# A change to a kernel

A Trainium2 kernel in raw Bass. Each change is traced through the code before it is run; then its result is given, and at the end why.

## The inputs

From the reference program:

~~~python
D_MODEL = 1024
BATCH = 1
SEQ = 256
DEPTH = 2
N_MIXERS = 2
HEAD_DIM = 64
N_HEADS = D_MODEL // HEAD_DIM
MIX_WIDTH = N_HEADS * HEAD_DIM
N_KV_A = max(1, N_HEADS // 8)
N_KV_B = max(1, N_HEADS // 4)
WINDOW = 128
MOBA_BLOCK = 256
MOBA_TOPK = 3
MOBA_Q_CHUNK = 16
ROPE_THETA = 10000.0
NORM_EPS = 1e-5
NEG = -1e30
N_LAYERS_A = (DEPTH + 1) // 2
N_LAYERS_B = DEPTH // 2
IN_A = 2 * MIX_WIDTH + 2 * N_KV_A * HEAD_DIM
IN_B = 2 * MIX_WIDTH + 2 * N_KV_B * HEAD_DIM
N_ATTN_HEADS = 8
N_KV_HEADS = 2
GQA_GROUP = N_ATTN_HEADS // N_KV_HEADS
ATTN_WIDTH = N_ATTN_HEADS * HEAD_DIM
KV_WIDTH = N_KV_HEADS * HEAD_DIM
ROPE_DIM = HEAD_DIM // 4
ROPE_THETA_2 = 500000.0
DILATED_PATTERNS = ((128, 1), (512, 4), (2048, 16))
ATTN_BLOCK = 128
SSM_HEAD_DIM = 64
SSM_HEADS = 16
SSM_INNER = SSM_HEADS * SSM_HEAD_DIM
SSM_GROUPS = 2
D_STATE = 128
CONV_WIDTH = 4
CHUNK = 128
CONV_CH = SSM_INNER + 2 * SSM_GROUPS * D_STATE
MIX_WIDTH_2 = ATTN_WIDTH + SSM_INNER
Q_END = ATTN_WIDTH
def setup_inputs(seed=0):
    out = dict(first_inputs(seed))
    for name, value in second_inputs(seed + 1).items():
        if name != "x":
            out[name + "_2"] = value
    return out
def setup_inputs(seed=0):
    import zlib
    import numpy as np
    out = dict(_drawn_inputs(seed))
    spreads = {}
    factors = {'norm_g': 4.859,
     'conv_b_2': 4.152,
     'ssm_norm_2': 2.849,
     'norm_ffn_2': 3.151,
     'final_norm_2': 2.86}
    for name, (base, spread) in spreads.items():
        noise = np.random.default_rng([zlib.crc32(name.encode()), seed]).standard_normal(out[name].shape)
        drawn = base * np.exp(spread * noise) if base else spread * noise
        out[name] = __import__('jax').numpy.asarray(drawn.astype(out[name].dtype))
    for name, factor in factors.items():
        out[name] = (out[name] * factor).astype(out[name].dtype)
    return out
~~~

## The kernel

This version passes the check below. Parts that the changes do not touch are left out, as marked.

~~~python
import math
from contextlib import ExitStack
import numpy as np
import concourse.bass as bass
from concourse import mybir
F32 = mybir.dt.float32
F32R = mybir.dt.float32r
BF16 = mybir.dt.bfloat16
I32 = mybir.dt.int32
ALU = mybir.AluOpType
ACT = mybir.ActivationFunctionType
AXX = mybir.AxisListType.X
S, D, P = 256, 1024, 128
M = S // P
KD = D // P
HD = 64
NEG = -1e30
EPS = 1e-5
SCALE = HD ** -0.5
FF = 2816
KF = FF // P
UPW = 256
NUP = FF // UPW
SSM = 1024
CONV = SSM + 512
NST = 128
SH = 16
NCT = CONV // P
RAW, SPLIT = 3, 3
SETUP_AT = 15
POOL_SPLITS = 6
POOL_BOTH = (2, 3)
AHEAD = 2
CH = 8 * 272
NSCR = 4
QC = 3 * P
C_ID, C_U, C_CT = 0, P, 2 * P
C_COS, C_SIN, C_INV = C_CT + QC, C_CT + QC + 2 * HD, C_CT + QC + 4 * HD
C_KEEP = C_INV + 8
C_MASK = C_KEEP
C_SEL = C_MASK + 3 * QC + P
C_ALL = C_SEL + 32
M_SCAN, M_SEL = 3 * QC, 3 * QC + P
# ... lines 44 to 81 left out
        self.kind, self.i = kind, i
        self.loads, self.outs, self.needs, self.size = loads, outs, needs, size
        self.first, self.last = first, last
        self.buf, self.before, self.src, self.dst, self.k0 = buf, before, src, dst, k0
        self.bank, self.banks, self.obank, self.block = bank, banks, obank, block
        self.m, self.n, self.u, self.g, self.j, self.t, self.q, self.mg = m, n, u, g, j, t, q, mg
        self.gain, self.added, self.of, self.what, self.rstd = gain, added, of, what, rstd
        self.att, self.head, self.pair, self.half, self.p, self.pv = att, head, pair, half, p, pv
        self.oev, self.den, self.es, self.z = oev, den, es, z
        self.nkv, self.dt, self.kind_of, self.ev, self.rope = nkv, dt, kind_of, ev, rope
        self.layer, self.conv, self.soft, self.sums = layer, conv, soft, sums
        self.xback, self.bback, self.state, self.decay = xback, bback, state, decay
class Bank:
    def __init__(self, at, before):
        self.at, self.before, self.freed = at, before, None
class Schedule:
    def __init__(self):
        self.steps, self.count, self.blocks, self.banks = [], {}, [], []
        self.parts, self.quarters, self.gains = 0, [], []
        self.soon, self.filled, self.added, self.turned, self.oturned = [], {}, {}, {}, {}
        self.pool_splits = []
        self.heads, self.loaded, self.mult_flips, self.plain_flips = 0, 0, 0, 0
    def step(self, kind, **of):
        s = Step(kind, self.count.get(kind, 0), **of)
        self.count[kind] = s.i + 1
        self.steps.append(s)
        return s
    def bank(self):
        n = len(self.banks)
        b = Bank(n % NSCR, self.banks[n - NSCR] if n >= NSCR else None)
        assert b.before is None or b.before.freed is not None, "a bank is taken before it is freed"
        self.banks.append(b)
        return b
    def block(self, width):
        g = len(self.blocks)
        b = {"pair": g % 2, "width": width, "before": self.blocks[g - 2] if g >= 2 else None,
             "evac": [None, None], "ready": [None, None]}
        self.blocks.append(b)
        return b
    def goes_on(self, work=()):
        if self.soon:
            self.soon.pop(0)()
        for f in work:
            f()
    def chunk(self, loads, outs, needs, first, last, beside=()):
        order = [(b, wd, ts, m) for b, wd, ts in outs for m in range(M)]
        s = self.step("chunk", loads=loads, outs=order, needs=needs, first=first, last=last,
                      size=sum(x[0] for x in loads))
        self.goes_on(beside)
        assert self.step("rest", of=s).i == s.i
        if last:
            for b, _, _, m in order[:-1]:
                self.parts += 1
                b["ready"][m] = ("part", self.parts)
            order[-1][0]["ready"][M - 1] = ("chunk_tensor", s.i + 1)
        return s
    def quarter(self, kind, **of):
        n = len(self.quarters)
        s = self.step(kind, buf=n % 2, before=self.quarters[n - 2] if n >= 2 else None, **of)
        self.quarters.append(None)
        return s
    def turn(self, src, dst, k0, m):
        b = self.bank()
        s = self.step("turn", src=src, dst=dst, k0=k0, m=m, bank=b)
        b.freed = (s, "vector")
        self.quarters[self.quarters.index(None)] = s
        return s
    def gain(self, src):
        if src is not None:
            self.loaded += 1
        g = {"src": src, "i": len(self.gains), "loaded": self.loaded, "users": [], "made": None}
        self.gains.append(g)
        return g
def attention(sc, n):
    a = sc.att
    if 2 <= n <= a["heads"] + 1:
        b = sc.bank()
        s = sc.step("flip", head=n - 2, att=a, bank=b, p=a["base"] + n - 2,
                    n=len(a["flip"]) + (sc.mult_flips if a["kind"] == "h" else sc.plain_flips))
        b.freed = (s, "vector" if a["kind"] == "h" else "scalar")
        a["flip"].append(s)
    if n < a["heads"]:
        b = sc.bank()
        s = sc.step("scores", head=n, att=a, bank=b, p=a["base"] + n)
        b.freed = (s, "scalar")
        a["scores"].append(s)
    if 3 <= n <= a["heads"] + 2:
        head = n - 3
        if head % 2 == 0:
            a["obank"] = sc.bank()
        s = sc.step("pv", head=head, att=a, bank=a["obank"], p=a["base"] + head)
        a["pv"].append(s)
        if head % 2 == 1:
            o = sc.step("oev", att=a, pair=head // 2, bank=a["obank"], pv=s)
            a["obank"].freed = (o, "scalar")
            a["oev"].append(o)
def add(sc, block, n, m):
    block["evac"][m] = sc.added[n, m] = sc.step("added", n=n, m=m, block=block)
def times_gain(sc, n, m):
    gain = sc.gain_now
    s = sc.quarter("gained", n=n, m=m, gain=gain, added=sc.added.get((n, m)))
    gain["users"].append(s)
    sc.filled[n, m] = s
def turn_x(sc, n, *ms):
    for m in ms or range(M):
        sc.turned[n, m] = sc.turn(sc.filled[n, m], "x", 4 * n, m)
def squares(sc, n):
    for m in range(M):
        sc.step("square", n=n, m=m, added=sc.added.get((n, m)))
def factor(sc, what):
    a = sc.step("meansq", what=what, of=sc.count["square"])
    sc.rstd = sc.step("newton", what=what, before=a)
def norm_goes_on(sc, mid):
    def second_half():
        turn_x(sc, 1, 0)
        squares(sc, 0)
        if mid:
            squares(sc, 1)
            factor(sc, "first")
    def factors():
        turn_x(sc, 1, 1)
        if mid:
            normed_residual(sc)
            squares(sc, 0)
            squares(sc, 1)
            factor(sc, "both")
        else:
            squares(sc, 1)
            factor(sc, "h")
    sc.soon += [second_half, factors]
def normed_residual(sc):
    for m in range(M):
        s = sc.step("final", m=m, rstd=sc.rstd)
        for n in range(2):
            sc.added[n, m] = s
def project_chunk(sc, w, cols, ks, block, first, last, beside=(), then=()):
    src = [(len(ks) * cw, (w, c0, cw, ks)) for c0, cw in cols]
    width = sum(cw for _, cw in cols)
    outs = [(block, width, [("x", k, i * width) for i, k in enumerate(ks)])]
    need = [[sc.turned[n, m] for n in range(2) if 4 * n in ks] for m in range(M)]
    sc.chunk(src, outs, need, first, last, beside)
    sc.goes_on(then)
def halves(sc, w, cols, a=(), b=(), c=()):
    blk = sc.block(sum(cw for _, cw in cols))
    project_chunk(sc, w, cols, [0, 1, 2, 3], blk, True, False, a, b)
    project_chunk(sc, w, cols, [4, 5, 6, 7], blk, False, True, c)
    return blk
def out_product(sc, w, kt, beside, mid=False):
    bs = [sc.block(512), sc.block(512)]
    c = 0
    for k0 in range(0, kt, 4):
        ks = list(range(k0, k0 + 4))
        end = k0 + 4 == kt
        for n in range(2):
            need = [[sc.oturned[k0 // 4, m]] for m in range(M)]
            def begin(n=n):
                if n == 0:
                    add(sc, bs[0], 0, 0)
                    times_gain(sc, 0, 0)
                else:
                    turn_x(sc, 0, 0)
                    add(sc, bs[1], 1, 0)
                    times_gain(sc, 1, 0)
            between, after = beside.get(c, ((), ()))
            if end:
                between = list(between) + [begin]
            sc.chunk([(4 * 512, (w, n * 512, 512, ks))],
                     [(bs[n], 512, [("o", k, i * 512) for i, k in enumerate(ks)])],
                     need, k0 == 0, end, between)
            sc.goes_on(after)
            c += 1
            if end:
                if n:
                    turn_x(sc, 0, 1)
                add(sc, bs[n], n, 1)
                times_gain(sc, n, 1)
    norm_goes_on(sc, mid)
def evacs(sc, b, kind, **of):
    for m in range(M):
        b["evac"][m] = sc.step(kind, m=m, block=b, rstd=sc.rstd, **of)
    return b["evac"][1]
def turn_keys(sc, a, kr):
    for t in range(a["nkv"] // 2):
        bk = sc.bank()
        s = sc.step("turn_k", t=t, rope=kr, bank=bk)
        bk.freed = (s, "scalar")
        a["tk"].append(s)
def turn_queries(sc, a, j, rq):
    for t in range(2):
        bk = sc.bank()
        s = sc.step("turn_q", j=j, t=t, rope=rq, bank=bk)
        bk.freed = (s, "scalar")
        a["tq"].append(s)
def fill_gates(sc, a, half, z):
    es = sc.step("sink", att=a, half=half) if a["kind"] == "a" else None
    den = sc.step("den", att=a, half=half, es=es, oev=a["oev"][4 * half + 3])
    a["gates"][half] = [sc.quarter("gate" if half and not m else "pool_gate", att=a, half=half, m=m, z=z, den=den) for m in range(M)]
def turn_gates(sc, a, half, *ms):
    for m in ms or range(M):
        sc.oturned[half, m] = sc.turn(a["gates"][half][m], "o", 4 * half, m)
def new_attention(sc, which, heads, nkv):
    if sc.heads:
        count_flips(sc)
    a = sc.att = {"kind": which, "heads": heads, "nkv": nkv, "scores": [], "flip": [], "pv": [], "oev": [],
                  "base": sc.heads, "tk": [], "tq": [], "gates": {}}
    sc.heads += heads
    return a
def count_flips(sc):
    if sc.att["kind"] == "h":
        sc.mult_flips += len(sc.att["flip"])
    else:
        sc.plain_flips += len(sc.att["flip"])
def mixer_ab(sc, which, w_in, w_out, nkv, mid=False):
    kvw = nkv * HD
    a = new_attention(sc, which, 16, nkv)
    def att(*ns):
        return [lambda n=n: attention(sc, n) for n in ns]
    kv = [(D, 2 * kvw)]
    b = halves(sc, w_in, [(0, 512)])
    ev = evacs(sc, b, "ev_q", j=0, kind_of=which)
    rq0 = sc.step("pool_rope" if nkv > 2 else "rope_q", j=0, kind_of=which, ev=ev)
    if nkv == 2:
        b = sc.block(2 * kvw)
        project_chunk(sc, w_in, kv, list(range(KD)), b, True, True)
    else:
        b = halves(sc, w_in, kv)
    ev = evacs(sc, b, "ev_kv", nkv=nkv, dt=None)
    kr = sc.step("rope_k", nkv=nkv, kind_of=which, ev=ev)
    if sc.heads == 16:
        bk = sc.bank()
        s = sc.step("taps", bank=bk)
        bk.freed = (s, "scalar")
    b = halves(sc, w_in, [(512, 512)], (), [lambda: turn_queries(sc, a, 0, rq0)], [lambda: turn_keys(sc, a, kr)])
    ev = evacs(sc, b, "ev_q", j=1, kind_of=which)
    rq1 = sc.step("pool_rope", j=1, kind_of=which, ev=ev)
    sc.goes_on(att(0))
    def queries():
        turn_queries(sc, a, 1, rq1)
        if mid:
            sc.step("mid_load", before=a["tq"][-1])
    b = halves(sc, w_in, [(D + 2 * kvw, 512)], att(1, 2), att(3, 4), [queries] + att(5, 6))
    za = evacs(sc, b, "ev_z", j=0, kind_of=which)
    sc.goes_on(att(7, 8))
    if mid:
        sc.gain_now = sc.gain(None)
        sc.gain_now["made"] = sc.step("mid_gain")
    b = halves(sc, w_in, [(D + 2 * kvw + 512, 512)], att(9, 10) + [lambda: fill_gates(sc, a, 0, za)], att(11, 12),
               att(13, 14))
    sc.goes_on([lambda: turn_gates(sc, a, 0)] + att(15, 16))
    zb = evacs(sc, b, "ev_z", j=1, kind_of=which)
    out_product(sc, w_out, KD, {
        0: (att(17), att(18) + [lambda: fill_gates(sc, a, 1, zb)]),
        1: ([lambda: turn_gates(sc, a, 1, 0)], [lambda: turn_gates(sc, a, 1, 1)])}, mid)
def hybrid(sc, layer, w, last_gain):
    a = new_attention(sc, "h", 8, 2)
    w_in, q0, kv0, z0, x0, dt0 = w["in"], 0, 512, 768, 1792, 3328
    scan = {}
    def att(*ns):
        return [lambda n=n: attention(sc, n) for n in ns]
    def conv(j, u):
        bk = sc.bank()
        s = sc.step("conv", j=j, u=u, bank=bk, ev=scan["ev", j], layer=layer,
                    conv=scan["silu", j - 1] if j else None)
        bk.freed = (s, "vector")
        scan["conv", j] = s
    def conv_silu(j):
        scan["silu", j] = sc.step("conv_silu", j=j, layer=layer, conv=scan["conv", j])
    def evac_x(b, j):
        scan["ev", j] = evacs(sc, b, "ev_x", j=j, conv=scan["conv", j - 1] if j else None)
    def back(j):
        b1, b2 = sc.bank(), sc.bank()
        s = sc.step("xback", j=j, banks=(b1, b2), conv=scan["silu", j + 1], sums=scan["sums"])
        b1.freed = b2.freed = (s, "scalar")
        scan["xback", j] = s
    def bback():
        b1, b2 = sc.bank(), sc.bank()
        s = sc.step("bback", banks=(b1, b2), conv=scan["silu", 0])
        b1.freed = b2.freed = (s, "scalar")
        scan["bback"] = s
    def sums():
        bk = sc.bank()
        scan["sums"] = sc.step("sums", bank=bk, before=scan["soft3"])
        bk.freed = (scan["sums"], "vector")
    def decay(g, m, i):
        bk = sc.bank()
        s = sc.step("decay", q=i, mg=(m, g), bank=bk, sums=scan["sums"], bback=scan["bback"])
        bk.freed = (s, "scalar")
        scan["decay", g, m, i] = s
    def state(g):
        bk = sc.bank()
        s = sc.step("state", g=g, bank=bk, xback=scan["xback", g], bback=scan["bback"])
        bk.freed = (s, "scalar")
        scan["state", g] = s
    def scanned(g, m):
        yb = sc.bank()
        for i in range(2):
            last = sc.step("diag", q=i, m=m, g=g, bank=yb, decay=scan["decay", g, m, i], xback=scan["xback", g])
        ob = None
        if m == 1:
            ob = sc.bank()
            last = sc.step("off", g=g, bank=ob, state=scan["state", g])
        y = sc.step("join", m=m, g=g, bank=yb, obank=ob, last=last, z=scan["z", g], xback=scan["xback", g])
        yb.freed = (y, "vector")
        if ob:
            ob.freed = (y, "vector")
    def group_norm(g):
        ra = sc.step("meansq", what="y", g=g, of=sc.count["join"])
        rb = sc.step("newton", what="y", g=g, before=ra)
        scan["y", g] = []
        for m in range(M):
            s = sc.quarter("ynorm", m=m, g=g, rstd=rb, gain=scan["gain"])
            scan["gain"]["users"].append(s)
            scan["y", g].append(s)
    def turn_y(g, *ms):
        for m in ms or range(M):
            sc.oturned[1 + g, m] = sc.turn(scan["y", g][m], "o", 4 + 4 * g, m)
    def do(f, *x):
        return [lambda: f(*x)]
    b = halves(sc, w_in, [(q0, 512)])
    ev = evacs(sc, b, "ev_q", j=0, kind_of="h")
    rq = sc.step("rope_q", j=0, kind_of="h", ev=ev)
    b = sc.block(272)
    project_chunk(sc, w_in, [(kv0, 256), (dt0, 16)], list(range(8)), b, True, True)
    ev = evacs(sc, b, "ev_kv", nkv=2, dt=layer)
    kr = sc.step("rope_k", nkv=2, kind_of="h", ev=ev)
    def soft(n):
        before = scan.get(f"soft{n - 1}")
        scan[f"soft{n}"] = sc.step(f"soft{n}", layer=layer, ev=ev, before=before)
    b = halves(sc, w_in, [(x0 + SSM, 512)], do(turn_queries, sc, a, 0, rq) + do(soft, 1),
               do(turn_keys, sc, a, kr) + do(soft, 2), att(0) + do(soft, 3))
    evac_x(b, 0)
    sc.goes_on(att(1))
    next_chunk = sc.count["chunk"]
    for i in range(POOL_SPLITS):
        if i in POOL_BOTH:
            sc.pool_splits.append((next_chunk + i, 0))
        sc.pool_splits.append((next_chunk + i, 1))
    b = halves(sc, w_in, [(x0, 512)], att(2) + do(sums), do(conv, 0, 0) + att(3), att(4) + do(conv, 0, 1))
    evac_x(b, 1)
    sc.goes_on(att(5))
    b = halves(sc, w_in, [(x0 + 512, 512)], do(conv_silu, 0) + att(6), do(conv, 1, 0) + att(7), att(8) + do(conv, 1, 1))
    evac_x(b, 2)
    sc.goes_on(att(9))
    scan["gain"] = sc.gain(("ssm_norm", layer))
    b = halves(sc, w_in, [(z0, 512)], do(conv_silu, 1) + att(10) + do(fill_gates, sc, a, 0, None), do(conv, 2, 0) + do(bback),
               do(back, 0) + do(conv, 2, 1))
    scan["z", 0] = evacs(sc, b, "ev_z", j=0, kind_of="h")
    sc.goes_on(do(conv_silu, 2) + do(turn_gates, sc, a, 0))
    b = halves(sc, w_in, [(z0 + 512, 512)], do(decay, 0, 0, 0) + do(decay, 0, 0, 1) + do(state, 0),
               do(back, 1) + do(scanned, 0, 0), do(decay, 0, 1, 0) + do(decay, 0, 1, 1))
    scan["z", 1] = evacs(sc, b, "ev_z", j=1, kind_of="h")
    sc.goes_on(do(scanned, 0, 1) + do(group_norm, 0))
    def next_gain():
        sc.gain_now = sc.gain(("norm_ffn", layer))
    out_product(sc, w["out"], 12, {
        0: (do(decay, 1, 0, 0) + do(state, 1), do(decay, 1, 0, 1)),
        1: (do(scanned, 1, 0) + do(turn_y, 0, 0), do(turn_y, 0, 1) + do(decay, 1, 1, 0) + do(decay, 1, 1, 1)),
        2: (do(scanned, 1, 1) + do(group_norm, 1) + do(next_gain), ()),
        3: (do(turn_y, 1, 0), do(turn_y, 1, 1))})
    pend = None
    hturn = []
    for u in range(NUP):
        b = sc.block(2 * UPW)
        for half in range(2):
            ks = list(range(4 * half, 4 * half + 4))
            sc.chunk([(4 * UPW, (w["gate"], u * UPW, UPW, ks)), (4 * UPW, (w["up"], u * UPW, UPW, ks))],
                     [(b, 2 * UPW, [("x", k, i * 2 * UPW) for i, k in enumerate(ks)])],
                     [[sc.turned[half, m]] for m in range(M)], half == 0, half == 1)
            sc.goes_on()
            if half == 0 and pend is not None:
                hturn.append(sc.turn(pend, "h", 2 * pend.u, 0))
                pend = None
        pend = sc.quarter("ev_up", u=u, block=b, rstd=sc.rstd)
        b["evac"] = [pend, pend]
    sc.gain_now = sc.gain(last_gain)
    b0, b1 = sc.block(512), sc.block(512)
    for j in range(KF // 2):
        if j == 1:
            hturn.append(sc.turn(pend, "h", 2 * pend.u, 0))
        def first_block_ends():
            for m in range(M):
                add(sc, b0, 0, m)
            for m in range(M):
                if layer == 0:
                    times_gain(sc, 0, m)
# ... lines 467 to 488 left out
    sc = Schedule()
    sc.gain_now = sc.gain(("norm_g", 0))
# ... lines 491 to 497 left out
    sc.gain_now = sc.gain(("norm_g", 1))
# ... lines 499 to 503 left out
def due(s):
    if s.kind == "begin":
        return [(0, 0), (0, 1)]
    if s.i < 2:
        return {("chunk", 0): [(1, 0), (1, 1)], ("rest", 0): [(2, 0)],
                ("chunk", 1): [(2, 1), (3, 0)], ("rest", 1): [(3, 1)]}[s.kind, s.i]
    return [(s.i + AHEAD, 0 if s.kind == "chunk" else 1)]
def half_of(c, half):
    return slice(half * c.size // 2, (half + 1) * c.size // 2)
PARTS = {
# ... lines 514 to 518 left out
    "scores": ("tensor", "vector", "scalar"), "flip": ("tensor", "scalar", "vector"), "pv": ("tensor",),
    "oev": ("scalar",), "sink": ("vector", "scalar"), "den": ("vector",), "gate": ("vector",), "pool_gate": ("gpsimd",), "pool_rope": ("gpsimd",),
    "soft1": ("vector", "scalar"), "soft2": ("vector", "scalar"), "soft3": ("vector",),
    "sums": ("tensor", "vector", "scalar"), "conv": ("tensor", "scalar", "vector"), "conv_silu": ("scalar",),
    "bback": ("tensor", "scalar"), "xback": ("tensor", "scalar", "gpsimd"), "state": ("tensor", "scalar"),
# ... lines 524 to 527 left out
def build(nc, t):
    def w3(ap):
        return ap.rearrange("(k p) n -> p k n", p=P)
# ... lines 531 to 533 left out
    sc = build_schedule(w)
# ... lines 535 to 538 left out
    def at(name, shape, dt, where=None):
        size = math.prod(shape[1:]) * (2 if dt == BF16 else 4)
        size = -(-size // 32) * 32
        if where is None:
            where = place[0]
            place[0] += size
        else:
            at.end = max(at.end, where + size)
        return nc.alloc_sbuf_tensor_at(name, shape, dt, offset=where), where + size
    def keep(name, shape, dt=F32):
        return at(name, shape, dt)[0]
# ... lines 550 to 559 left out
    masks = keep("masks", [P, 3 * QC + P + 32], BF16)
    csum = keep("csum", [P, P], BF16)
    identb = keep("identb", [P, P], BF16)
# ... lines 563 to 583 left out
    base = place[0]
# ... lines 585 to 598 left out
        def put(name, shape, dt=F32, where=None):
            x, e = at(f"{tag}_{name}", shape, dt, p[0] if where is None else where)
            b[name + "_at"] = (p[0] if where is None else where)
            if where is None:
                p[0] = e
            b[name] = x
            return e
        nkv, heads = (2, 8) if hybrid_ else (4, 16)
# ... lines 607 to 658 left out
    psum = [nc.alloc_psum_tensor(f"bank{i}", [P, 512], F32) for i in range(8)]
    sem = {}
    for kind, who in PARTS.items():
        for e in who:
            sem[kind, e] = nc.alloc_semaphore(f"{kind}_{e}")
    raw_in = [nc.alloc_semaphore(f"raw_in{i}") for i in range(RAW)]
    part_done = nc.alloc_semaphore("part_done")
    x_in = nc.alloc_semaphore("x_in")
    const_in = nc.alloc_semaphore("const_in")
    masks_in = nc.alloc_semaphore("masks_in")
    sinks_in = nc.alloc_semaphore("sinks_in")
    small_in = nc.alloc_semaphore("small_in")
    mid_in = nc.alloc_semaphore("mid_in")
    x_first = [nc.alloc_semaphore(f"x_first{m}") for m in range(M)]
    raw_first = nc.alloc_semaphore("raw_first")
    gain_in = nc.alloc_semaphore("gain_in")
    setup_dve = nc.alloc_semaphore("setup_vector")
    setup_act = nc.alloc_semaphore("setup_scalar")
    out_done = [nc.alloc_semaphore(f"out_done{m}") for m in range(M)]
    chain = {e: nc.alloc_semaphore(f"chain_{e}") for e in ("vector", "scalar", "gpsimd")}
    links = {"vector": 0, "scalar": 0, "gpsimd": 0}
    def ended(eng, step, who):
        eng.wait_ge(sem[step.kind, who], step.i + 1)
    def freed(eng, bank):
        if bank.before is not None:
            step, who = bank.before.freed
            if step.kind == "flip":
                eng.wait_ge(sem["flip", who], step.n + 1)
            else:
                ended(eng, step, who)
        return psum[4 + bank.at]
    def ready(eng, block, m):
        name, v = block["ready"][m]
        eng.wait_ge(part_done if name == "part" else sem["chunk", "tensor"], v)
        return psum[2 * block["pair"] + m]
    def link(eng, who, ins):
        links[who] += 1
        ins.then_inc(chain[who], 1)
        eng.wait_ge(chain[who], links[who])
    def split_done(eng, i, half):
        if (i, half) in sc.pool_splits:
            eng.wait_ge(sem["chunk", "gpsimd"], sc.pool_splits.index((i, half)) + 1)
        else:
            eng.wait_ge(sem["chunk", "vector"], 2 * i + half + 1 - sum(x < (i, half) for x in sc.pool_splits))
    def split_low(engine, c, half):
        r, cols = c.i % SPLIT, half_of(c, half)
        return engine.tensor_tensor(lo[r][:, cols], raw[c.i % RAW][:, cols], hi[r][:, cols].bitcast(F32),
                                    ALU.subtract)
    def norm_parts(s):
        if s.what == "y":
            g = slice(2 * s.g, 2 * s.g + 2)
            return rmy[:, 0, g], rmy[:, 1, g], rmy[:, 2, g], newt[:, 1 + s.g, :]
        return sumsq, rms[:, 0, :], rms[:, 2 if s.what == "first" else 1, :], newt[:, 0, :]
    def spread(ap, shape):
        return ap.broadcast_to(shape)
# ... lines 714 to 717 left out
    NSMALL = 6
# ... lines 719 to 763 left out
    def _(pe):
        def transpose(out, in_):
            return nc.tensor.transpose(out, in_, ident)
        pe.wait_ge(const_in, 16)
        for s in sc.steps:
# ... lines 769 to 808 left out
            elif s.kind == "turn_k":
                B = A if s.rope.kind_of != "h" else Hb
                ended(pe, s.rope, "vector")
                bank = freed(pe, s.bank)
                for g in range(2):
                    for m in range(M):
                        kd = B["kdup"][:, m, 2 * s.t + g, :, :].rearrange("p a d -> p (a d)")
                        last = transpose(bank[:, (2 * g + m) * P:(2 * g + m + 1) * P], kd)
                last.then_inc(sem["turn_k", "tensor"], 1)
            elif s.kind == "turn_q":
                B = A if s.rope.kind_of != "h" else Hb
                ended(pe, s.rope, PARTS[s.rope.kind][-1])
                bank = freed(pe, s.bank)
                for g in range(2):
                    for m in range(M):
                        c0 = s.j * 512 + (2 * s.t + g) * P
                        last = transpose(bank[:, (2 * g + m) * P:(2 * g + m + 1) * P], B["q"][:, m, c0:c0 + P])
                last.then_inc(sem["turn_q", "tensor"], 1)
            elif s.kind == "scores":
                a, hd = s.att, s.head
                B = Hb if a["kind"] == "h" else A
                kv = hd // (a["heads"] // a["nkv"])
                ended(pe, a["tk"][-1], "scalar")
                ended(pe, a["tq"][hd // 4], "scalar")
                bank = freed(pe, s.bank)
                mk = {"a": 0, "b": 1, "h": 2}[a["kind"]]
                nc.tensor.matmul(bank[:, 0:QC], identb[:, :], masks[:, mk * QC:(mk + 1) * QC], start=True, stop=False)
                r = 64 * (hd % 2)
                q, k = B["qT"], B["kT"]
                nc.tensor.matmul(bank[:, 0:P], q[r:r + 64, hd // 2, 0:P], k[r:r + 64, kv, 0:P], start=False, stop=False)
                nc.tensor.matmul(bank[:, P:QC], q[r:r + 64, hd // 2, P:S], k[r:r + 64, kv, 0:S],
                                 start=False, stop=True).then_inc(sem["scores", "tensor"], 1)
            elif s.kind == "flip":
                a = s.att
                B = Hb if a["kind"] == "h" else A
                ended(pe, a["scores"][s.head], "scalar")
                bank = freed(pe, s.bank)
                pr = B[f"prob{s.p % 2}"]
                for i in range(3):
                    last = transpose(bank[:, i * P:(i + 1) * P], pr[:, i * P:(i + 1) * P])
                last.then_inc(sem["flip", "tensor"], 1)
            elif s.kind == "pv":
                a, hd = s.att, s.head
                B = Hb if a["kind"] == "h" else A
                kv = hd // (a["heads"] // a["nkv"])
                pe.wait_ge(sem["flip", "vector" if a["kind"] == "h" else "scalar"], a["flip"][hd].n + 1)
                bank = freed(pe, s.bank) if hd % 2 == 0 else psum[4 + s.bank.at]
                pt, v = B[f"probT{s.p % 2}"], B["v1"]
                W1 = HD + 1
                c0 = (hd % 2) * 2 * W1
                nc.tensor.matmul(bank[:, c0:c0 + W1], pt[:, 0:P], v[:, 0, kv, :], start=True, stop=True)
                nc.tensor.matmul(bank[:, c0 + W1:c0 + 2 * W1], pt[:, P:2 * P], v[:, 0, kv, :], start=True, stop=False)
                nc.tensor.matmul(bank[:, c0 + W1:c0 + 2 * W1], pt[:, 2 * P:QC], v[:, 1, kv, :],
                                 start=False, stop=True).then_inc(sem["pv", "tensor"], 1)
            elif s.kind == "sums":
                ended(pe, s.before, "vector")
                bank = freed(pe, s.bank)
                da = Hb["da"][:, 0, :]
                nc.tensor.matmul(bank[:, 0:32], upper, da, start=True, stop=True)
                nc.tensor.matmul(bank[:, 32:64], ones[:, :], da, start=True, stop=True)
                nc.tensor.matmul(bank[0:96, 64:64 + P], Hb["da"][:, :, :].rearrange("p a s -> p (a s)"), upper,
                                 start=True, stop=True).then_inc(sem["sums", "tensor"], 1)
            elif s.kind == "conv":
                ended(pe, s.ev, "scalar")
                bank = freed(pe, s.bank)
                for i in range(2):
                    for m in range(M):
                        c0 = (2 * s.u + i) * P
                        last = transpose(bank[:, (2 * i + m) * P:(2 * i + m + 1) * P], Hb["xin"][:, m, c0:c0 + P])
                last.then_inc(sem["conv", "tensor"], 1)
            elif s.kind == "bback":
                ended(pe, s.conv, "scalar")
# ... lines 881 to 888 left out
                for g in range(2):
                    last = transpose(bank[:, g * P:(g + 1) * P], ct[:, 8 + g, 0:P])
                last.then_inc(sem["bback", "tensor"], 1)
            elif s.kind == "xback":
                ended(pe, s.conv, "scalar")
# ... lines 894 to 898 left out
            elif s.kind == "state":
# ... lines 900 to 902 left out
                nc.tensor.matmul(bank[:, :], Hb["bt"][:, s.g, :], Hb["xgd"][:, s.g * 512:(s.g + 1) * 512],
                                 start=True, stop=True).then_inc(sem["state", "tensor"], 1)
            elif s.kind == "decay":
                m, g = s.mg
# ... lines 907 to 925 left out
            elif s.kind == "off":
                ended(pe, s.state, "scalar")
                bank = freed(pe, s.bank)
                nc.tensor.matmul(bank[:, :], Hb["cT"][:, 10 + s.g, P:S], Hb["st"][:, s.g * 512:(s.g + 1) * 512],
                                 start=True, stop=True).then_inc(sem["off", "tensor"], 1)
    @blk.scalar
    def _(act):
        def split(c, half):
            if c.i == 0:
                act.wait_ge(raw_in[0] if half else raw_first, 16)
            elif half == 0:
                act.wait_ge(raw_in[c.i % RAW], arrived[c.i])
            if half == 0 and c.i >= SPLIT:
                act.wait_ge(sem["chunk", "tensor"], c.i - SPLIT + 1)
            cols = half_of(c, half)
            nc.scalar.activation(hi[c.i % SPLIT][:, cols], raw[c.i % RAW][:, cols], ACT.Copy)\
              .then_inc(sem["chunk", "scalar"], 1)
        def done(ins, s):
            ins.then_inc(sem[s.kind, "scalar"], 1)
        def load_small():
            act.dma_start(sinks[:, 0, :], t["sinks_a"][0].partition_broadcast(P)).then_inc(sinks_in, 16)
            with nc.allow_non_contiguous_dma("a column of positions"):
                act.dma_start(posi[:, :], t["positions_2"][0].rearrange("(m p) -> p m", p=P)).then_inc(small_in, 16)
            for n, name in enumerate(("dt_bias_2", "a_log_2", "d_skip_2")):
                act.dma_start(small[:, :, n, :], t[name].partition_broadcast(P)).then_inc(small_in, 16)
            act.dma_start(stage[:, :], t["cst"][:, C_KEEP:C_ALL]).then_inc(masks_in, 16)
            act.dma_start(taps_in[0:8 * NCT, :], t["conv_w_2"].rearrange("l t (c p) -> (l t c) p", p=P))\
               .then_inc(small_in, 16)
            act.dma_start(taps_in[8 * NCT:10 * NCT, :], t["conv_b_2"].rearrange("l (c p) -> (l c) p", p=P))\
               .then_inc(small_in, 16)
        junked = []
        def square_sum(x, out, s):
            if junked:
                ended(act, junked[-1], "scalar")
            done(nc.scalar.activation(junk[:, :], x, ACT.Square, accum_out=out), s)
            junked.append(s)
        for s in sc.steps:
# ... lines 963 to 990 left out
            elif s.kind == "ev_kv":
                ended(act, s.rstd, "vector")
                bank = ready(act, s.block, s.m)
                B = Hb if s.dt is not None else A
# ... lines 995 to 1003 left out
            elif s.kind == "ev_q":
# ... lines 1005 to 1008 left out
                B = Hb if s.kind_of == "h" else A
                done(nc.scalar.activation(B["q"][:, s.m, s.j * 512:(s.j + 1) * 512], bank[:, :], ACT.Copy,
                                          scale=rms[:, 1, s.m:s.m + 1]), s)
            elif s.kind == "ev_z":
                bank = ready(act, s.block, s.m)
                B = Hb if s.kind_of == "h" else A
# ... lines 1015 to 1043 left out
            elif s.kind == "turn_k":
                B = A if s.rope.kind_of != "h" else Hb
# ... lines 1046 to 1048 left out
            elif s.kind == "turn_q":
                B = A if s.rope.kind_of != "h" else Hb
# ... lines 1051 to 1054 left out
            elif s.kind == "scores":
                a, hd = s.att, s.head
                B = Hb if a["kind"] == "h" else A
                act.wait_ge(sem["scores", "vector"], s.i + 1)
                if s.i >= 2:
                    act.wait_ge(sem["flip", "tensor"], s.i - 1)
                bank, pr = psum[4 + s.bank.at], B[f"prob{s.p % 2}"]
                nc.scalar.activation(pr[:, 0:P], bank[:, 0:P], ACT.Exp, scale=SCALE, bias=shift[:, hd, 0:1])
                done(nc.scalar.activation(pr[:, P:QC], bank[:, P:QC], ACT.Exp, scale=SCALE,
                                          bias=shift[:, hd, 1:2]), s)
            elif s.kind == "flip" and s.att["kind"] != "h":
                act.wait_ge(sem["flip", "tensor"], s.i + 1)
                if s.i >= 2:
                    act.wait_ge(sem["pv", "tensor"], s.i - 1)
                done(nc.scalar.activation(A[f"probT{s.p % 2}"][:, :], psum[4 + s.bank.at][:, 0:QC], ACT.Copy), s)
            elif s.kind == "oev":
                a = s.att
                B = Hb if a["kind"] == "h" else A
# ... lines 1073 to 1086 left out
            elif s.kind == "sums":
                act.wait_ge(sem["sums", "vector"], s.i + 1)
                nc.scalar.activation(Hb["dec"][:, :], Hb["dif"][:, :], ACT.Exp)
                done(nc.scalar.activation(Hb["ecs"][:, :], Hb["ncs"][:, 1, :], ACT.Exp, scale=-1.0), s)
            elif s.kind == "conv":
                if s.i == 0:
                    act.wait_ge(sem["taps", "scalar"], 1)
                act.wait_ge(sem["conv", "tensor"], s.i + 1)
                if s.conv is not None:
                    ended(act, s.conv, "scalar")
# ... lines 1097 to 1108 left out
            elif s.kind == "bback":
                act.wait_ge(sem["bback", "tensor"], s.i + 1)
                nc.scalar.activation(Hb["cb"][:, :, :, :].rearrange("p m g l -> p (m g l)"),
                                     psum[4 + s.banks[0].at][:, :], ACT.Copy)
# ... lines 1113 to 1138 left out
    def _(pool):
        def row(name, layer):
            whole = {"final": t["final_norm_2"], "final_g": t["final_g"]}
            return (whole[name] if name in whole else gain_rows[name][layer]).partition_broadcast(P)
        def load_gain(g):
            if g["i"]:
                ended(pool, sc.gains[g["i"] - 1]["users"][-1], "vector")
            pool.dma_start(gains[:, :], row(*g["src"])).then_inc(gain_in, 16)
# ... lines 1147 to 1150 left out
        after = {id(sc.gains[g["i"] - 1]["users"][-1]): g for g in sc.gains[1:] if g["src"] is not None}
        for s in sc.steps:
# ... lines 1153 to 1184 left out
            if s.kind == "pool_gate":
                B = Hb if s.att["kind"] == "h" else A
# ... lines 1187 to 1215 left out
    def _(dve):
        tt, ts, stt = nc.vector.tensor_tensor, nc.vector.tensor_scalar, nc.vector.scalar_tensor_tensor
        def chained(ins):
            link(dve, "vector", ins)
        def split(c, half):
            dve.wait_ge(sem["chunk", "scalar"], 2 * c.i + half + 1)
            split_low(nc.vector, c, half).then_inc(sem["chunk", "vector"], 1)
        def done(ins, s):
            ins.then_inc(sem[s.kind, "vector"], 1)
        def rope(x, cos, sin, t1, t2, half):
            tt(t1, x, cos, ALU.mult)
            tt(t2[..., 0:half], x[..., half:2 * half], sin[..., 0:half], ALU.mult)
            chained(tt(t2[..., half:2 * half], x[..., 0:half], sin[..., half:2 * half], ALU.mult))
            return tt(x, t1, t2, ALU.add)
# ... lines 1230 to 1245 left out
        def set_up():
            dve.wait_ge(masks_in, 16)
            dve.wait_ge(sinks_in, 16)
            nc.vector.memset(ones[:, :], 1.0)
            ts(sinks[:, 1, :], sinks[:, 0, :], -1.0, None, ALU.mult)
            nc.vector.tensor_copy(identb[:, :], ident)
            chained(nc.vector.tensor_copy(masks[:, :], stage[:, :]))
# ... lines 1253 to 1272 left out
        def tables():
            dve.wait_ge(setup_act, 2)
            for f, sign in enumerate((1.0, -1.0)):
                ts(trig[:, :, f, 0:8], sine[:, :, f, :], sign, None, ALU.mult)
                ts(trig[:, :, f, 8:16], sine[:, :, f, :], 1.0, None, ALU.mult)
            chained(ts(small[:, :, 1, :], small[:, :, 1, :], -1.0, None, ALU.mult))
        for s in sc.steps:
# ... lines 1280 to 1318 left out
            elif s.kind == "meansq":
                sq, ms, _, _ = norm_parts(s)
                if s.what == "y":
                    dve.wait_ge(sem["join", "scalar"], s.of)
                    done(ts(ms, sq, 1.0 / 512, EPS, ALU.mult, ALU.add), s)
                else:
                    dve.wait_ge(sem["square", "scalar"], s.of)
                    q = sumsq[:, :].rearrange("p (m n) -> p m n", n=2)
                    chained(tt(ms, q[:, :, 0], q[:, :, 1], ALU.add))
# ... lines 1328 to 1351 left out
            elif s.kind == "rope_k":
                B = Hb if s.kind_of == "h" else A
# ... lines 1354 to 1362 left out
            elif s.kind == "rope_q":
                B = Hb if s.kind_of == "h" else A
# ... lines 1365 to 1374 left out
            elif s.kind == "scores":
                a, hd = s.att, s.head
                dve.wait_ge(sem["scores", "tensor"], s.i + 1)
                rm = rowmax[:, s.i % 2, :]
                nc.vector.tensor_reduce(rm[:, 0:1], psum[4 + s.bank.at][:, 0:P], AXX, ALU.max)
# ... lines 1380 to 1384 left out
            elif s.kind == "flip" and s.att["kind"] == "h":
                dve.wait_ge(sem["flip", "tensor"], s.i + 1)
                if s.i >= 2:
                    dve.wait_ge(sem["pv", "tensor"], s.i - 1)
                done(tt(Hb[f"probT{s.p % 2}"][:, :], psum[4 + s.bank.at][:, 0:QC], mult, ALU.mult), s)
            elif s.kind == "sink":
                dve.wait_ge(sem["scores", "vector"], s.att["scores"][8 * s.half + 7].i + 1)
                e = slice(8 * s.half, 8 * s.half + 8)
                done(tt(esink[:, e, :], shift[:, e, :], spread(sinks[:, 0, e].unsqueeze(2), [P, 8, M]), ALU.add), s)
            elif s.kind == "den":
                B = Hb if s.att["kind"] == "h" else A
# ... lines 1396 to 1403 left out
            elif s.kind == "gate":
                B = Hb if s.att["kind"] == "h" else A
# ... lines 1406 to 1444 left out
            elif s.kind == "sums":
                dve.wait_ge(sem["sums", "tensor"], s.i + 1)
                bank = psum[4 + s.bank.at]
                chained(ts(Hb["ncs"][:, :, :].rearrange("p m s -> p (m s)"), bank[:, 0:32], -1.0, None, ALU.mult))
# ... lines 1449 to 1456 left out
            elif s.kind == "conv":
                dve.wait_ge(sem["conv", "scalar"], s.i + 1)
                cw, bank = convw[:, s.layer, :, :], psum[4 + s.bank.at]
                for tap in range(1, 4):
# ... lines 1461 to 1518 left out
_INS = ["x", "norm_g", "w_in_a", "sinks_a", "w_in_b", "w_out", "positions_2", "norm_mix_2", "w_in_2", "conv_w_2",
        "conv_b_2", "dt_bias_2", "a_log_2", "d_skip_2", "ssm_norm_2", "w_out_2", "norm_ffn_2", "w_gate_2",
        "w_up_2", "w_down_2", "final_norm_2", "final_g"]
def kernel(**inputs):
# ... lines 1523 to 1526 left out
    for name in _INS:
        a = np.ascontiguousarray(inputs[name])
        arrays[f"in_{name}"] = a
        t[name] = nc.dram_tensor(f"in_{name}", a.shape, mybir.dt.from_np(a.dtype), kind="ExternalInput").ap()
    c = constants()
    arrays["in_cst"] = c
    t["cst"] = nc.dram_tensor("in_cst", c.shape, F32, kind="ExternalInput").ap()
    t["out"] = nc.dram_tensor("out", (1, S, D), F32, kind="ExternalOutput").ap()
# ... lines 1535 to 1538 left out
~~~

## The check

Each version is built for the chip and then run in the instruction-level simulator with its race detector on. The run must end, and the outputs must be finite and agree with the reference within bounds. A version can fail by a data race, a semaphore race, a deadlock, NaN or inf, wrong values, a read of memory that it has not written, or a refusal by the build. The simulator fills memory that was never written with NaN and refuses most reads of bytes that still belong to an earlier tile.

## Change 1, to the kernel above

~~~diff
--- before.py
+++ after.py
@@ -154,27 +154,30 @@
         return g
 def attention(sc, n):
     a = sc.att
-    if 2 <= n <= a["heads"] + 1:
-        b = sc.bank()
-        s = sc.step("flip", head=n - 2, att=a, bank=b, p=a["base"] + n - 2,
-                    n=len(a["flip"]) + (sc.mult_flips if a["kind"] == "h" else sc.plain_flips))
-        b.freed = (s, "vector" if a["kind"] == "h" else "scalar")
-        a["flip"].append(s)
-    if n < a["heads"]:
-        b = sc.bank()
-        s = sc.step("scores", head=n, att=a, bank=b, p=a["base"] + n)
-        b.freed = (s, "scalar")
-        a["scores"].append(s)
-    if 3 <= n <= a["heads"] + 2:
-        head = n - 3
-        if head % 2 == 0:
-            a["obank"] = sc.bank()
-        s = sc.step("pv", head=head, att=a, bank=a["obank"], p=a["base"] + head)
-        a["pv"].append(s)
-        if head % 2 == 1:
-            o = sc.step("oev", att=a, pair=head // 2, bank=a["obank"], pv=s)
-            a["obank"].freed = (o, "scalar")
-            a["oev"].append(o)
+    pairs = a["heads"] // 2
+    if 2 <= n <= pairs + 1:
+        a["obank"] = sc.bank()
+        for head in (2 * n - 4, 2 * n - 3):
+            s = sc.step("pv", head=head, att=a, bank=a["obank"], p=a["base"] + head)
+            a["pv"].append(s)
+        o = sc.step("oev", att=a, pair=head // 2, bank=a["obank"], pv=s)
+        a["obank"].freed = (o, "scalar")
+        a["oev"].append(o)
+    if 1 <= n <= pairs:
+        for head in (2 * n - 2, 2 * n - 1):
+            b = sc.bank()
+            s = sc.step("flip", head=head, att=a, bank=b, p=a["base"] + head,
+                        n=len(a["flip"]) + (sc.mult_flips if a["kind"] == "h" else sc.plain_flips))
+            b.freed = (s, "vector" if a["kind"] == "h" else "scalar")
+            a["flip"].append(s)
+    if n < pairs:
+        b0, b1 = sc.bank(), sc.bank()
+        s0 = sc.step("scores", head=2 * n, att=a, bank=b0, p=a["base"] + 2 * n)
+        s1 = sc.step("scores", head=2 * n + 1, att=a, bank=b1, p=a["base"] + 2 * n + 1, of=s0)
+        s0.pair = s1
+        for b, s in ((b0, s0), (b1, s1)):
+            b.freed = (s, "scalar")
+            a["scores"].append(s)
 def add(sc, block, n, m):
     block["evac"][m] = sc.added[n, m] = sc.step("added", n=n, m=m, block=block)
 def times_gain(sc, n, m):
@@ -319,18 +322,18 @@
         turn_queries(sc, a, 1, rq1)
         if mid:
             sc.step("mid_load", before=a["tq"][-1])
-    b = halves(sc, w_in, [(D + 2 * kvw, 512)], att(1, 2), att(3, 4), [queries] + att(5, 6))
+    b = halves(sc, w_in, [(D + 2 * kvw, 512)], att(1), att(2), [queries] + att(3))
     za = evacs(sc, b, "ev_z", j=0, kind_of=which)
-    sc.goes_on(att(7, 8))
+    sc.goes_on(att(4))
     if mid:
         sc.gain_now = sc.gain(None)
         sc.gain_now["made"] = sc.step("mid_gain")
-    b = halves(sc, w_in, [(D + 2 * kvw + 512, 512)], att(9, 10) + [lambda: fill_gates(sc, a, 0, za)], att(11, 12),
-               att(13, 14))
-    sc.goes_on([lambda: turn_gates(sc, a, 0)] + att(15, 16))
+    b = halves(sc, w_in, [(D + 2 * kvw + 512, 512)], att(5) + [lambda: fill_gates(sc, a, 0, za)], att(6),
+               att(7))
+    sc.goes_on([lambda: turn_gates(sc, a, 0)] + att(8))
     zb = evacs(sc, b, "ev_z", j=1, kind_of=which)
     out_product(sc, w_out, KD, {
-        0: (att(17), att(18) + [lambda: fill_gates(sc, a, 1, zb)]),
+        0: (att(9), [lambda: fill_gates(sc, a, 1, zb)]),
         1: ([lambda: turn_gates(sc, a, 1, 0)], [lambda: turn_gates(sc, a, 1, 1)])}, mid)
 def hybrid(sc, layer, w, last_gain):
     a = new_attention(sc, "h", 8, 2)
@@ -410,20 +413,17 @@
     b = halves(sc, w_in, [(x0 + SSM, 512)], do(turn_queries, sc, a, 0, rq) + do(soft, 1),
                do(turn_keys, sc, a, kr) + do(soft, 2), att(0) + do(soft, 3))
     evac_x(b, 0)
-    sc.goes_on(att(1))
     next_chunk = sc.count["chunk"]
     for i in range(POOL_SPLITS):
         if i in POOL_BOTH:
             sc.pool_splits.append((next_chunk + i, 0))
         sc.pool_splits.append((next_chunk + i, 1))
-    b = halves(sc, w_in, [(x0, 512)], att(2) + do(sums), do(conv, 0, 0) + att(3), att(4) + do(conv, 0, 1))
+    b = halves(sc, w_in, [(x0, 512)], att(1) + do(sums), do(conv, 0, 0), att(2) + do(conv, 0, 1))
     evac_x(b, 1)
-    sc.goes_on(att(5))
-    b = halves(sc, w_in, [(x0 + 512, 512)], do(conv_silu, 0) + att(6), do(conv, 1, 0) + att(7), att(8) + do(conv, 1, 1))
+    b = halves(sc, w_in, [(x0 + 512, 512)], do(conv_silu, 0) + att(3), do(conv, 1, 0), att(4) + do(conv, 1, 1))
     evac_x(b, 2)
-    sc.goes_on(att(9))
     scan["gain"] = sc.gain(("ssm_norm", layer))
-    b = halves(sc, w_in, [(z0, 512)], do(conv_silu, 1) + att(10) + do(fill_gates, sc, a, 0, None), do(conv, 2, 0) + do(bback),
+    b = halves(sc, w_in, [(z0, 512)], do(conv_silu, 1) + att(5) + do(fill_gates, sc, a, 0, None), do(conv, 2, 0) + do(bback),
                do(back, 0) + do(conv, 2, 1))
     scan["z", 0] = evacs(sc, b, "ev_z", j=0, kind_of="h")
     sc.goes_on(do(conv_silu, 2) + do(turn_gates, sc, a, 0))
@@ -825,19 +825,26 @@
                         last = transpose(bank[:, (2 * g + m) * P:(2 * g + m + 1) * P], B["q"][:, m, c0:c0 + P])
                 last.then_inc(sem["turn_q", "tensor"], 1)
             elif s.kind == "scores":
+                if s.of is not None:
+                    continue
                 a, hd = s.att, s.head
                 B = Hb if a["kind"] == "h" else A
                 kv = hd // (a["heads"] // a["nkv"])
                 ended(pe, a["tk"][-1], "scalar")
                 ended(pe, a["tq"][hd // 4], "scalar")
                 bank = freed(pe, s.bank)
+                both = (bank, freed(pe, s.pair.bank))
                 mk = {"a": 0, "b": 1, "h": 2}[a["kind"]]
-                nc.tensor.matmul(bank[:, 0:QC], identb[:, :], masks[:, mk * QC:(mk + 1) * QC], start=True, stop=False)
-                r = 64 * (hd % 2)
+                for bank in both:
+                    nc.tensor.matmul(bank[:, 0:QC], identb[:, :], masks[:, mk * QC:(mk + 1) * QC],
+                                     start=True, stop=False)
                 q, k = B["qT"], B["kT"]
-                nc.tensor.matmul(bank[:, 0:P], q[r:r + 64, hd // 2, 0:P], k[r:r + 64, kv, 0:P], start=False, stop=False)
-                nc.tensor.matmul(bank[:, P:QC], q[r:r + 64, hd // 2, P:S], k[r:r + 64, kv, 0:S],
-                                 start=False, stop=True).then_inc(sem["scores", "tensor"], 1)
+                for r, bank in zip((0, 64), both):
+                    nc.tensor.matmul(bank[:, 0:P], q[r:r + 64, hd // 2, 0:P], k[r:r + 64, kv, 0:P],
+                                     start=False, stop=False)
+                for r, bank in zip((0, 64), both):
+                    nc.tensor.matmul(bank[:, P:QC], q[r:r + 64, hd // 2, P:S], k[r:r + 64, kv, 0:S],
+                                     start=False, stop=True).then_inc(sem["scores", "tensor"], 1)
             elif s.kind == "flip":
                 a = s.att
                 B = Hb if a["kind"] == "h" else A
~~~

### Trace

1. Diff by hunk.
 - `attention`: n now counts pairs. The order inside one call becomes pv,pv,oev, then flip,flip, then scores,scores. It touches the four scratch banks, `s.n`, `a["oev"]`, and new uses of `of` and `pair`.
 - `mixer_ab`, five calls: the `att` indices become 1,2,3 / 4 / 5,6,7 / 8 / 9.
 - `hybrid`: the indices become 0,1,2,3,4,5, and the lone `sc.goes_on(att(1))`, `att(5)` and `att(9)` calls go.
 - PE "scores": the second step of a pair is skipped; the first writes both banks, with rows 0:64 and 64:128.

2. Coverage of n. Heads 16 gives `pairs` = 8: scores at n=0..7, flips at 1..8, pv at 2..9. The mixer calls 0;1,2,3;4;5,6,7;8;9, which is every value once. Heads 8 gives `pairs` = 4, needing 0..5, and the hybrid calls 0,1,2,3,4,5. No head is lost. For oev, `head` after the loop is 2n-3, so `head // 2` = n-2: pairs 0..7.

3. Does a removed `goes_on` lose a `sc.soon` entry? `goes_on` pops one entry per call. `norm_goes_on` adds two, `second_half` and `factors`. The next `project_chunk` calls `goes_on` once inside `chunk` and once with `then`, so both are gone after the first chunk of the next projection. At the removed places, after `evac_x`, `sc.soon` is already empty. The FFN adds nothing in between, because these calls come first in `hybrid`. The chunk count used by `next_chunk` is not altered either, so `pool_splits` is unchanged.

4. Scratch bank ring. In a middle call (n=3), let the first bank be k. obank=k, flips k+1 and k+2, scores k+3 and k+4. The last one reuses obank's slot, so its `before` is obank, and `a["obank"].freed` was set to oev earlier in the same call. The assertion in `bank` holds. For `b0, b1 = sc.bank(), sc.bank()`, b1's predecessor is three banks before b0, never b0 itself. At n=0 only two banks are taken, and their predecessors (turn_k, turn_q, taps and the like) have `freed` set at creation.

5. Can PE's early wait for the second bank close a cycle? At s0, PE runs `both = (bank, freed(pe, s.pair.bank))`. For n=3 that waits for oev on the scalar engine. The scalar engine walks oev, flip copy, flip copy, exp, exp; oev needs only pv, which PE issued earlier. The flip copies need the PE flips, which also precede s0. In the hybrid, the flip's evacuation is on DVE, before the DVE part of the scores. Nothing before s0 waits for anything after it. s1 on PE is skipped, but its two deliverables (the bank write and the increment) come at s0, which is earlier than before for all readers.

6. `sem["scores", "tensor"]`. The last loop increments on each of its two matmuls: for n=0 values 1 and 2, for n=7 in the first mixer 15 and 16. DVE waits `s.i + 1`: 1 for s0, 2 for s1. Increment 1 belongs to rows 0:64 in bank b0, increment 2 to b1. The Trainium skill's TensorE page says matmuls start and complete in program order, so value 1 means b0 is complete. Only PE increments it. After value 1, PE writes only b1, so DVE's `tensor_reduce` on b0 meets no bank conflict.

7. Row tiles. The K=64 matmuls at r=0 and r=64 may run together in the array. The skill's PSUM page warns that different row tiles writing one bank collide. Here r=0 always goes to b0 and r=64 always to b1, in both loops, and the two slots differ. The mask matmuls are full-height and precede them. The later transposes and pv matmuls go to banks whose users are waited for through `freed`. The two open accumulation groups lie in different banks, so neither `start=True` clears the other's bits; in each bank columns 0:P and P:QC accumulate onto the mask as before.

8. Shared operands. The first head is even and supplies `kv`, `hd // 2` and `hd // 4` for both. With group sizes 16/2=8, 16/4=4 and 8/2=4, heads 2n and 2n+1 share kv. `hd // 2` is n for both, and `hd // 4` is the same as well. For head 8 in the mixer, `a["tq"][2]` is needed; it is created in `queries`, before att(3), while head 8 comes with att(4). For head 15 it is tq[3]. The hybrid needs only tq[0] and tq[1]. `turn_keys` comes before att(0) in both.

9. prob ring of two. Exp for i=2 writes prob0 after `flip` tensor ≥ 1, so flip 0 has read it; i=3 waits 2. At n=7, i=14 and 15 wait 13 and 14. Those flips stand before the scores in the same call, hence the reversed order of the blocks: scores first would have stalled for ever. At a boundary, i=16 waits 15 and all 16 flips are issued.

10. probT ring of two. The flip copy for i=2 waits `pv` tensor ≥ 1, and i=3 waits 2. At n=2, pv 0 and 1 precede flips 2 and 3. pv for head 1 waits `a["flip"][1].n + 1` = 2. The first hybrid has n starting at `mult_flips` = 0 on the vector semaphore, and a later mixer continues `plain_flips`; `len(a["flip"])` is read before the append, so the counts run on by one.

11. obank. The even head calls `freed`, the odd reuses the bank at columns 130:260. Each pv group is closed before the next `start=True`, so cleared bits hurt no open sum. oev takes `pv=s`, the odd head; its engine lines are left out.

12. Gates. `fill_gates` half 0 reads `a["oev"][3]`, made at n=5, and follows att(5) in the mixer and in the hybrid. For kind "a" its `sink` step also needs `scores[7]`, made at n=3. Half 1 reads oev[7], made at n=9, and sits in the slot after att(9). The `quarter` and `turn` order is the same.

13. Earlier reads. pv 0 now comes at n=2, sooner than before. v1 comes from `ev_kv` on the scalar engine, before the Exp whose semaphore flip 0 waits for; pv follows that flip. rowmax slots are alternated on DVE with `s.i % 2`, and shift is indexed by head; the closing lines of that block are left out.

14. New names. `s.of is not None` needs `of` to default to None; the signature is left out, though `conv` and `dt` are tested the same way in printed code. `s0.pair = s1` sets an attribute that `Step` already has. Placement of overlaid buffers is left out too; attention phases start in the same slots and end no later.

15. Weighing. No fault was found in counts, rings, banks or order. The riskiest new access is PE's write of the second scores bank at the first step; it is closed by `freed(pe, s.pair.bank)` and by s1's bank being obank's successor with oev issued earlier. The remaining doubt is in unseen waits and overlays. The forecast is a pass.

Verdict before the run: it passes the check (chance of passing: 88 in 100).

### Result

The version passed the check. It also gave the right result on a Trainium2 chip.

## Why change 1 passed

A near version deadlocked:

~~~text
DeadlockException: Deadlock detected!
simulate(): machine quiescent with 43 timeline(s) still parked — deadlock:
  core 0 I-192: parked on SemWait { wait: SyncWait { sync_type: semaphore, id: 102, ant_name: Some("chunk_vector"), wait_mode: sem_ge_imm, wait_value: Some(17), wait_reg: None }, receive_overhead_ns: 0 }
  core 0 I-6179: parked on SemWait { wait: SyncWait { sync_type: semaphore, id: 134, ant_name: Some("pv_tensor"), wait_mode: sem_ge_imm, wait_value: Some(1), wait_reg: None }, receive_overhead_ns: 8 }
[cut]
~~~

From that version to this one:

~~~diff
--- before.py
+++ after.py
@@ -156,4 +156,12 @@
     a = sc.att
     pairs = a["heads"] // 2
+    if 2 <= n <= pairs + 1:
+        a["obank"] = sc.bank()
+        for head in (2 * n - 4, 2 * n - 3):
+            s = sc.step("pv", head=head, att=a, bank=a["obank"], p=a["base"] + head)
+            a["pv"].append(s)
+        o = sc.step("oev", att=a, pair=head // 2, bank=a["obank"], pv=s)
+        a["obank"].freed = (o, "scalar")
+        a["oev"].append(o)
     if 1 <= n <= pairs:
         for head in (2 * n - 2, 2 * n - 1):
@@ -171,12 +179,4 @@
             b.freed = (s, "scalar")
             a["scores"].append(s)
-    if 2 <= n <= pairs + 1:
-        a["obank"] = sc.bank()
-        for head in (2 * n - 4, 2 * n - 3):
-            s = sc.step("pv", head=head, att=a, bank=a["obank"], p=a["base"] + head)
-            a["pv"].append(s)
-        o = sc.step("oev", att=a, pair=head // 2, bank=a["obank"], pv=s)
-        a["obank"].freed = (o, "scalar")
-        a["oev"].append(o)
 def add(sc, block, n, m):
     block["evac"][m] = sc.added[n, m] = sc.step("added", n=n, m=m, block=block)
~~~

The pair order could most easily have broken at the `probT` ring and the four-bank ring together.

The scalar copy of flip 2 waits `act.wait_ge(sem["pv", "tensor"], s.i - 1)`, that is 1, because `probT0` must first be read by pv 0. PE's pv 0 takes its bank with `freed(pe, s.bank)`.

In the near version the call n=2 ran flips, scores, pv. With n=0 taking banks k and k+1 and n=1 taking k+2 to k+5, flips 2 and 3 take k+6 and k+7, scores 4 and 5 take k+8 and k+9, and `obank` is k+10. Its predecessor is k+6, flip 2's bank, so pv 0 waits for the scalar flip count to reach 3. That copy waits for pv 0: a cycle.

The message shows a wait on `pv_tensor` for 1, likely this copy. The `chunk_vector` wait for 17 is likely downstream.

Here the `if 2 <= n <= pairs + 1` block comes first. `obank` is k+6 and its predecessor k+2 is flip 0's bank, whose copy needs no pv. The deciding rule comes from the code: a bank's earlier user must be able to finish without the step that takes the bank.

The paired writes stay apart because `both` names two banks, each passed through `freed`.

The trace in hindsight. The forecast was right. Step 10 decided it: at n=2 "pv 0 and 1 precede flips 2 and 3". It did not follow the `obank` predecessor, the other half of the cycle; step 4 looked at the ring at n=0 and n=3, not at n=2.

Step 9 is false in "scores first would have stalled for ever". With only those two blocks exchanged, flip 0 at n=1 takes k+4, freed by the Exp of scores 0, so PE reaches it and the Exp of scores 2 gets its count (not run).

Step 13 is false in "sooner than before": in the mixers pv 0 keeps its slot, and in the hybrid it moves from beside `do(conv, 0, 0)` to beside `do(conv, 0, 1)`, later.

Steps 11, 13 and 14 rested on left-out lines. The pass settles their doubts for this check.

To carry over. When steps that share a bank ring are reordered, find each taken bank's predecessor at the first full call, and check that its release does not wait, through another buffer ring, on the step taking the bank.
